# A change to a kernel

A Trainium2 kernel in Tile. Each change is traced through the code before it is run; then its result is given, and at the end why.

## The inputs

From the reference program:

~~~python
D_MODEL = 1024
BATCH = 1
SEQ = 512
DEPTH = 2
GRID_W = 64
CTX_LEN = 256
N_HEADS = 8
HEAD_DIM = 64
V_DIM = 2 * HEAD_DIM
QK_W = N_HEADS * 2 * HEAD_DIM
ATTN_W = N_HEADS * V_DIM
Q_BLOCK = 128
ROPE_BASE = 10000.0
ROPE_AXIS_DIM = HEAD_DIM // 2
SSM_W = D_MODEL // 2
SSM_GROUP = 16
SSM_GROUPS = SSM_W // SSM_GROUP
SSM_STATE = 64
N_GROUPS = 4
EXPERTS_PER_GROUP = 8
N_EXPERTS = N_GROUPS * EXPERTS_PER_GROUP
TOP_K = 2
EXPERT_HIDDEN = D_MODEL // 2
MOE_BLOCK = 128
KVU_W = QK_W + ATTN_W + SSM_W
IN_W = KVU_W + QK_W + 2 * D_MODEL
ALPHA = (2.0 * DEPTH) ** 0.25
BETA = (8.0 * DEPTH) ** -0.25
LN_EPS = 1e-5
MOD_INIT = 0.5
kernel_name = 'hybrid_diffattn_s5_hmoe_prefix_trunk'
~~~

The reference program's inputs, by name, type and shape:

~~~text
x: float32 [1, 512, 1024]
c: float32 [1, 1024]
ctx: float32 [1, 256, 1024]
c_ctx: float32 [1024]
w_mod: float32 [2, 1024, 6144]
b_mod: float32 [2, 6144]
w_in: float32 [2, 1024, 5632]
lam_q1: float32 [2, 64]
lam_k1: float32 [2, 64]
lam_q2: float32 [2, 64]
lam_k2: float32 [2, 64]
subln_g: float32 [2, 128]
ssm_a_re: float32 [2, 2, 32, 64]
ssm_a_im: float32 [2, 2, 32, 64]
ssm_log_dt: float32 [2, 2, 32]
ssm_b_re: float32 [2, 2, 32, 64, 16]
ssm_b_im: float32 [2, 2, 32, 64, 16]
ssm_c_re: float32 [2, 2, 32, 16, 64]
ssm_c_im: float32 [2, 2, 32, 16, 64]
ssm_d: float32 [2, 512]
w_glu: float32 [2, 512, 512]
b_glu: float32 [2, 512]
w_pa: float32 [2, 1024, 1024]
w_ps: float32 [2, 512, 1024]
w_o: float32 [2, 1024, 1024]
ln1_g: float32 [2, 1024]
ln1_b: float32 [2, 1024]
router_g_w: float32 [2, 1024, 4]
router_g_b: float32 [2, 4]
router_e_w: float32 [2, 1024, 32]
router_e_b: float32 [2, 32]
moe_w1: float32 [2, 32, 1024, 512]
moe_w3: float32 [2, 32, 1024, 512]
moe_w2: float32 [2, 32, 512, 1024]
ln2_g: float32 [2, 1024]
ln2_b: float32 [2, 1024]
~~~

## The kernel

This version passes the check below. Parts that the changes do not touch are left out, as marked.

~~~python
import math
from contextlib import ExitStack
import numpy as np
import concourse.bass as bass
from concourse import mybir
F32 = mybir.dt.float32
F32R = mybir.dt.float32r
I32 = mybir.dt.int32
AF = mybir.ActivationFunctionType
ALU = mybir.AluOpType
AX = mybir.AxisListType
PSUM = bass.MemoryType.PSUM
DRAM = bass.MemoryType.DRAM
P = 128
D = 1024
LAT = 512
CTX = 256
TOK = LAT + CTX
DEPTH = 2
NH = 8
G = 32
NST = 64
GC = 16
STEP = 8
NBLK = TOK // STEP
NCTXB = CTX // STEP
NE = 32
FF = 512
LN_EPS = 1e-5
SMALL = 64
# ... lines 31 to 40 left out
def _layout(inp):
# ... lines 42 to 54 left out
    kq = [pairs(wk), pairs(wq), wv.reshape(DEPTH, D, 4, 256)]
    cols.append(np.stack(kq, axis=3).reshape(DEPTH, D, 12, 256))
# ... lines 57 to 107 left out
    rope = np.stack([np.tile(np.cos(ang), (4, 1)), np.tile(np.sin(ang), (4, 1))], axis=1)
# ... lines 109 to 112 left out
class Tags:
    def __init__(self, pool, bufs):
        self.p, self.bufs = pool, bufs
    def tile(self, shape, dtype, name, tag, bufs=None):
        return self.p.tile(shape, dtype, name=name, tag=tag, bufs=bufs or self.bufs[tag])
class Trunk:
    def __init__(self, ctx, tc, a):
# ... lines 120 to 122 left out
        self.cp = ctx.enter_context(tc.tile_pool(name="cp", reuse_waits="tile", bufs=1))
        self.dp = ctx.enter_context(tc.tile_pool(name="dp", reuse_waits="tile", bufs=1, space=DRAM))
# ... lines 125 to 129 left out
        self.ident, self.tri, self.sel2, self.eye16 = k[:, 0:128], k[:, 128:256], k[:, 256:258], k[:, 272:288]
        self.mhalf = cp.tile([P, 1], F32, name="mhalf")
        nc.vector.memset(self.mhalf, -0.5)
        self.ones = cp.tile([P, P], F32, name="ones")
# ... lines 134 to 146 left out
    def pool(self, es, name, bufs=1, **kw):
        if "space" not in kw:
            kw["reuse_waits"] = "tile"
        return es.enter_context(self.tc.tile_pool(name=name, bufs=bufs, **kw))
    def fill(self, n=1):
        while n and self.fillers:
            try:
                next(self.fillers[0])
                n -= 1
            except StopIteration:
                self.fillers.pop(0)
    def split(self, hi, lo, src, eng=None):
        nc = self.nc
        nc.scalar.activation(hi, src, AF.Copy)
        (eng or nc.gpsimd).tensor_tensor(lo, src, hi.bitcast(F32), op=ALU.subtract)
# ... lines 162 to 177 left out
    def mod_init(self, l0_only=False):
# ... lines 179 to 182 left out
        nc.scalar.activation(th, cr, AF.Tanh, scale=0.5)
# ... lines 184 to 188 left out
        for l in range(DEPTH):
            self.modc.append(cp.tile([P, 16, 2], F32, name=f"modc{l}"))
# ... lines 191 to 194 left out
    def mod_chunk(self, l, n):
        nc, a = self.nc, self.a
        raws = []
        for h in range(2):
            raw = self.wr.tile([P, 4, 256], F32, name="raw", tag="raw")
# ... lines 200 to 224 left out
    def make_hx(self, l):
        nc, a, pp = self.nc, self.a, self.pp
        self.hh = self.hp.tile([P, 8, TOK], F32R, name="hh")
        self.hl = self.hp.tile([P, 8, TOK], F32R, name="hl")
        xs = []
        for t in range(6):
            x = self.xp.tile([P, D], F32, name=f"x{t}", tag=f"x{t}")
            if l == 0:
                src = a["ctx"][t * P:(t + 1) * P] if t < 2 else a["x"][(t - 2) * P:(t - 1) * P]
            else:
                src = self.d_x[1][t * P:(t + 1) * P]
# ... lines 236 to 249 left out
    def w_chunk(self, src, pool=None, tag="w{}"):
        nc = self.nc
        hi, lo = [], []
        n = 256
        for h in range(src.shape[1] // 1024):
            raw = self.wr.tile([P, 4, 256], F32, name="raw", tag="raw")
            nc.sync.dma_start(raw.rearrange("p k c -> p (k c)"), src[:, h * 1024:(h + 1) * 1024])
            wh = (pool or self.wp).tile([P, 4, 256], F32R, name="wh", tag=tag.format("h", h))
            wl = (pool or self.wp).tile([P, 4, 256], F32R, name="wl", tag=tag.format("l", h))
            self.split(wh, wl, raw)
            hi += [wh[:, k] for k in range(4)]
            lo += [wl[:, k] for k in range(4)]
        return hi, lo
    def mm3(self, ps, lhs, rhs, first, last):
        nc = self.nc
        (ah, al), (bh, bl) = lhs, rhs
        nc.tensor.matmul(ps, ah, bh, start=first, stop=False)
        nc.tensor.matmul(ps, ah, bl, start=False, stop=False)
        nc.tensor.matmul(ps, al, bh, start=False, stop=last)
    def proj_t(self, ps, w, lo, hi):
        for k in range(8):
            self.mm3(ps, (w[0][k], w[1][k]), (self.hh[:, k, lo:hi], self.hl[:, k, lo:hi]), k == 0, k == 7)
# ... lines 272 to 275 left out
    def ssm_params(self, l):
# ... lines 277 to 281 left out
        are, aim, dt = t32("are"), t32("aim"), t32("dt")
# ... lines 283 to 293 left out
        v.tensor_tensor(er, are, dt, op=ALU.mult)
# ... lines 295 to 297 left out
        v.tensor_scalar(n, n, ROUND, None, ALU.subtract)
# ... lines 299 to 316 left out
        v.tensor_tensor(t1, are, are, op=ALU.mult)
        v.tensor_tensor(t2, aim, aim, op=ALU.mult)
        v.tensor_tensor(den, t1, t2, op=ALU.add)
        v.reciprocal(den, den)
        am = t32("am")
        v.tensor_scalar(am, pr[:, 1], 1.0, None, ALU.subtract)
        v.tensor_tensor(t1, am, are, op=ALU.mult)
# ... lines 324 to 328 left out
        v.tensor_tensor(fi, t1, t2, op=ALU.subtract)
        v.tensor_tensor(fi, fi, den, op=ALU.mult)
        q = tp.tile([P, 4, G], F32, name="q")
        def cmul(orr, oi, xr, xi, yr, yi, tmp, eng=v):
            eng.tensor_tensor(orr, xr, yr, op=ALU.mult)
            eng.tensor_tensor(tmp, xi, yi, op=ALU.mult)
            eng.tensor_tensor(orr, orr, tmp, op=ALU.subtract)
# ... lines 336 to 348 left out
        for i, t in enumerate((pr, pi)):
# ... lines 350 to 355 left out
            self.p9.append(p9)
            self.pw.append(pw)
# ... lines 358 to 366 left out
    def ssm_in(self, ch, eng):
        nc, pp, st = self.nc, self.pp, self.st
        g0 = 4 * ch
        W = [st.tile([P, 4, 8, GC], F32, name=f"W{i}", tag=f"W{i}", bufs=2) for i in range(2)]
        tmp = st.tile([P, 4, 8, GC], F32, name="Wt", tag="Wt" + ("v" if eng is nc.vector else "p"))
# ... lines 372 to 376 left out
        for i in range(2):
            ps = pp.tile([P, 512], F32, name="Bps", tag="s")
            for g in range(4):
                nc.tensor.transpose(ps[:, g * P:(g + 1) * P], W[i][:, g].rearrange("p s c -> p (s c)"), self.ident)
            b = st.tile([P, 4, P], F32, name=f"B{i}", tag=f"B{i}", bufs=8)
            nc.scalar.copy(b.rearrange("p g n -> p (g n)"), ps)
            B.append(b)
        return B
    def ssm_v(self, ch, B):
        nc, pp = self.nc, self.pp
        g0 = 4 * ch
        V = self.V
        for gg in range(2):
# ... lines 390 to 395 left out
            nc.scalar.copy(V[0:64, :, gs], pv[0:64])
            nc.vector.tensor_copy(V[64:128, :, gs, 0:NCTXB], pv[64:128, :, :, NCTXB - 1::-1])
            nc.vector.tensor_copy(V[64:128, :, gs, NCTXB:NBLK], pv[64:128, :, :, NBLK - 1:NCTXB - 1:-1])
    def ssm_scan(self, eng):
        st, V = self.st, self.V
        for i in range(1, NBLK):
            t1 = self.sp.tile([P, 2, G], F32, name="sc1", tag="sc1", bufs=2)
            t2 = self.sp.tile([P, 2, G], F32, name="sc2", tag="sc2", bufs=2)
            prev = V[:, :, :, i - 1]
            eng.tensor_tensor(t1, prev, self.A8r, op=ALU.mult)
            eng.tensor_tensor(t2, prev[:, ::-1], self.A8i, op=ALU.mult)
            eng.tensor_tensor(t1, t1, V[:, :, :, i], op=ALU.add)
            eng.tensor_tensor(V[:, :, :, i], t1, t2, op=ALU.add)
    def ssm_kern(self, ch, eng):
        nc, pp, st = self.nc, self.pp, self.st
        g0 = 4 * ch
        T = [st.tile([P, 4, 9, GC], F32, name=f"T{i}", tag=f"T{i}", bufs=2) for i in range(2)]
        tmp = st.tile([P, 4, 9, GC], F32, name="Tt", tag="Tt" + ("v" if eng is nc.vector else "p"))
# ... lines 414 to 416 left out
        self.cmul(T[0], T[1], x[0], x[1], y[0], y[1], tmp, eng)
        Gt = [st.tile([P, 4, 8, GC], F32, name=f"G{i}", tag=f"G{i}", bufs=self.gbufs) for i in range(2)]
        nc.scalar.copy(Gt[0][0:64], T[0][0:64, :, 1:9])
        nc.scalar.copy(Gt[0][64:128], T[0][64:128, :, 0:8])
        nc.scalar.activation(Gt[1][0:64], T[1][0:64, :, 1:9], AF.Copy, scale=-1.0)
        nc.scalar.activation(Gt[1][64:128], T[1][64:128, :, 0:8], AF.Copy, scale=-1.0)
        E = self.E
        for i in range(2):
            nc.vector.tensor_copy(E[i][0:64, :, 7:15], T[i][0:64, :, 0:8])
            nc.vector.tensor_copy(E[i][64:128, :, 0:8], T[i][64:128, :, 1:9])
# ... lines 427 to 432 left out
        nc.scalar.copy(L, ps[:, 0:240])
# ... lines 434 to 440 left out
    def ssm_out(self, ch, Gt, M, Yj):
        nc, pp, st = self.nc, self.pp, self.st
        g0 = 4 * ch
        X = st.tile([P, 2, 4, NBLK], F32, name="X", tag="X", bufs=2)
        V = self.V
        gs = slice(g0, g0 + 4)
        nc.gpsimd.memset(X[0:64, :, :, 0:1], 0.0)
        nc.gpsimd.memset(X[64:128, :, :, NCTXB - 1:NCTXB], 0.0)
        nc.scalar.copy(X[0:64, :, :, 1:NBLK], V[0:64, :, gs, 0:NBLK - 1])
        nc.vector.tensor_copy(X[64:128, :, :, 0:NCTXB - 1], V[64:128, :, gs, NCTXB - 2::-1])
        nc.vector.tensor_copy(X[64:128, :, :, NCTXB:NBLK], V[64:128, :, gs, NBLK - 2:NCTXB - 2:-1])
        ps = pp.tile([P, 512], F32, name="Yps", tag="s")
        for g in range(4):
            o = ps[0:NBLK, g * P:(g + 1) * P]
            nc.tensor.matmul(o, X[:, 0, g], Gt[0][:, g].rearrange("p s c -> p (s c)"), start=True, stop=False)
            nc.tensor.matmul(o, X[:, 1, g], Gt[1][:, g].rearrange("p s c -> p (s c)"), start=False, stop=False)
# ... lines 457 to 459 left out
    def gelu(self, y, t):
        nc = self.nc
        nc.scalar.activation(t, y, AF.Square)
        nc.gpsimd.tensor_scalar(t, t, 0.044715, 1.0, ALU.mult, ALU.add)
        nc.vector.tensor_tensor(t, t, y, op=ALU.mult)
        nc.scalar.activation(t, t, AF.Tanh, scale=GELU_C)
        nc.gpsimd.tensor_scalar(t, t, 0.5, 0.5, ALU.mult, ALU.add)
        nc.vector.tensor_tensor(y, y, t, op=ALU.mult)
    def u_proj(self, l):
        nc, pp = self.nc, self.pp
        for n in range(2):
            w = self.w_chunk(self.a["w_in"][l, n])
            for t in range(6):
                u = self.st.tile([P, 256], F32, name="u", tag="u", bufs=2)
                ps = pp.tile([P, 512], F32, name="ups", tag="pj")
                self.proj_r(ps[:, 0:256], w, t)
                nc.scalar.copy(u, ps[:, 0:256])
                nc.sync.dma_start(self.d_u[t * P:(t + 1) * P, n * 256:(n + 1) * 256], u)
    def u_turn(self, ch):
# ... lines 479 to 484 left out
        for g in range(4):
            nc.tensor.transpose(ps[:, g * NBLK:(g + 1) * NBLK], ug[:, g].rearrange("p s c -> p (s c)"), self.ident[0:NBLK, 0:NBLK])
        nc.vector.tensor_copy(self.U[:, 4 * ch:4 * ch + 4].rearrange("p g j -> p (g j)"), ps[:, 0:4 * NBLK])
    def mixers(self, l, own):
        nc, a, tc, pool = self.nc, self.a, self.tc, self.pool
        lo = self.segs(l)[0][0]
        with ExitStack() as es:
            self.pp = Tags(pool(es, "pp1", space=PSUM), {"pj": 3, "s": 3, "T": 1, "O": 1})
            self.mtags = "T", "O"
            self.gp = pool(es, "gp")
            with ExitStack() as e1:
                self.sp = pool(e1, "ssm_p")
                with ExitStack() as et:
                    self.spt = pool(et, "ssm_pt", side="right")
# ... lines 499 to 504 left out
                with ExitStack() as e2:
                    self.st = pool(e2, "ssm_t", side="right")
                    engs = [nc.gpsimd if ch in (2, 5, 7) else nc.vector for ch in range(8)]
                    B = [self.ssm_in(ch, engs[ch]) for ch in range(3)]
                    with ExitStack() as ex:
                        self.xp = pool(ex, "xp", side="right")
                        if own:
                            self.mod_init()
                            for n in range(8):
                                self.mod_chunk(l, n)
                        self.make_hx(l)
                    self.U = eu.tile([P, G, NBLK], F32, name="U")
                    self.V = pool(e1, "ssm_v").tile([P, 2, G, NBLK], F32, name="V")
                    self.u_proj(l)
                    self.fillers = [self.both(self.gates(l), self.mod_chunks(l, 8, 24 if own else 8))]
                    for ch in range(3, 8):
                        B.append(self.ssm_in(ch, engs[ch]))
                    self.fill(1)
                    for ch in range(8):
                        self.u_turn(ch)
                        self.ssm_v(ch, B[ch])
                        self.fill(ch % 2)
                self.st = st = pool(e1, "ssm_o", side="right")
                self.gbufs = 3
                self.E = [st.tile([P, 4, 15, GC], F32, name=f"E{i}") for i in range(2)]
                for t in self.E:
                    nc.gpsimd.memset(t, 0.0)
                K = [self.ssm_kern(ch, nc.gpsimd) for ch in range(2)]
                self.ssm_scan(nc.vector)
                K.append(self.ssm_kern(2, nc.gpsimd))
                self.fill(7)
                for ct in range(4):
                    Yj = st.tile([NBLK, 8, P], F32, name="Yj", tag="Yj")
                    for h in range(2):
                        ch = 2 * ct + h
                        if ch + 3 < 8:
                            K.append(self.ssm_kern(ch + 3, nc.gpsimd if ch == 2 else nc.vector))
                        self.ssm_out(ch, *K[ch], Yj[:, :, 64 * h:64 * h + 64])
                        self.fill(1)
                    y = st.tile([P, NBLK, 8], F32, name="y", tag="y")
                    for sh in range(2):
                        ps = self.pp.tile([P, 512], F32, name="ytp", tag="s")
                        for s in range(4):
                            nc.tensor.transpose(ps[:, s * NBLK:(s + 1) * NBLK], Yj[:, 4 * sh + s], self.ident[0:NBLK, 0:NBLK])
                        nc.scalar.copy(y[:, :, 4 * sh:4 * sh + 4].rearrange("p j s -> p s j"), ps[:, 0:4 * NBLK].rearrange("p (s j) -> p s j", s=4))
                    y = y.rearrange("p j s -> p (j s)")[:, lo:]
                    t = st.tile([P, TOK], F32, name="yt", tag="yt")
                    self.gelu(y, t[:, lo:])
                    nc.sync.dma_start(self.d_y[ct][:, lo:], y)
            self.glu(l)
    @staticmethod
    def both(a, b):
        for _ in a:
            next(b, None)
            yield
        yield from b
    def gates(self, l):
        nc, a = self.nc, self.a
        lo = self.segs(l)[0][0]
        for q, n4 in ((q, n4) for q in (1, 0) for n4 in range(4)):
            for n in range(2):
                w = self.w_pair(a["w_in"][l, 2 + 4 * q + n4][:, n * 1024:(n + 1) * 1024])
                g = self.gp.tile([P, TOK], F32, name="gt", tag="gt", bufs=1)
                for s0, s1 in self.segs(l):
                    ps = self.pp.tile([P, 512], F32, name="gps", tag="pj")
                    self.proj_t(ps[:, 0:s1 - s0], w, s0, s1)
                    nc.scalar.activation(g[:, s0:s1], ps[:, 0:s1 - s0], AF.Tanh, scale=0.5)
                nc.gpsimd.tensor_scalar(g[:, lo:], g[:, lo:], 0.5, 0.5, ALU.mult, ALU.add)
                nc.sync.dma_start(self.d_gate[q, 2 * n4 + n][:, lo:], g[:, lo:])
                yield
    def lam(self, l, lam_init):
        nc, ap = self.nc, self.ap
        r = ap.tile([P, 4, 64], F32, name="lamr")
        nc.scalar.dma_start(r.rearrange("p i d -> p (i d)"), self.a["lam"][l].rearrange("i d -> (i d)")[None, :].to_broadcast([P, 256]))
        e = ap.tile([P, 2], F32, name="lame")
        pr = ap.tile([P, 2, 64], F32, name="lamp")
        rr = r.rearrange("p (i t) d -> p i t d", t=2)
        nc.vector.tensor_tensor(pr, rr[:, :, 0], rr[:, :, 1], op=ALU.mult)
        nc.vector.tensor_reduce(e, pr, axis=AX.X, op=ALU.add)
        self.exp(ap, e)
# ... lines 585 to 737 stand in the diff
        t = pool.tile([P, D], F32, name=name, tag=tag or name)
        self.nc.sync.dma_start(t, src.to_broadcast([P, D]))
        return t
    def modrow(self, pool, l, v, sec, name, tag=None):
        return self.row(pool, name, self.d_mod[l][v:v + 1, sec * D:(sec + 1) * D], tag)
    def w_pair(self, src):
        nc = self.nc
        raw = self.wr.tile([P, 8, P], F32, name="raw", tag="raw")
        nc.sync.dma_start(raw.rearrange("p k c -> p (k c)"), src)
        wh = self.wp.tile([P, 8, P], F32R, name="wh", tag="wh")
        wl = self.wp.tile([P, 8, P], F32R, name="wl", tag="wl")
        self.split(wh, wl, raw)
        return [wh[:, k] for k in range(8)], [wl[:, k] for k in range(8)]
    def glu(self, l):
        nc, pp, a = self.nc, self.pp, self.a
        with ExitStack() as es:
            gq = self.pool(es, "gq")
            lo = self.segs(l)[0][0]
            b = gq.tile([P, 4], F32, name="bglu")
            nc.scalar.dma_start(b, a["b_glu"][l])
            nc.vector.tensor_scalar(b, b, 0.5, None, ALU.mult)
            gh, gl, sh, sl = (gq.tile([P, 4, TOK], F32R, name=n) for n in ("gh", "gl", "sh", "sl"))
            gs = []
            for ct in range(4):
                y = gq.tile([P, TOK], F32, name="gy", tag="gy", bufs=4)
                nc.sync.dma_start(y[:, lo:], self.d_y[ct][:, lo:])
                self.split(gh[:, ct, lo:], gl[:, ct, lo:], y[:, lo:], nc.vector)
                gs.append(y)
            for n2 in range(2):
                w = self.w_pair(a["w_glu"][l, n2])
                for n in range(2):
                    nn = 2 * n2 + n
                    t = gq.tile([P, TOK], F32, name="gs_", tag="gt_", bufs=2)
                    for s0, s1 in self.segs(l):
                        ps = pp.tile([P, 512], F32, name="glps", tag="pj")
                        for k in range(4):
                            self.mm3(ps[:, 0:s1 - s0], (w[0][4 * n + k], w[1][4 * n + k]), (gh[:, k, s0:s1], gl[:, k, s0:s1]), k == 0, k == 3)
                        nc.scalar.activation(t[:, s0:s1], ps[:, 0:s1 - s0], AF.Tanh, bias=b[:, nn:nn + 1], scale=0.5)
                    nc.gpsimd.tensor_scalar(t[:, lo:], t[:, lo:], 0.5, 0.5, ALU.mult, ALU.add)
                    nc.vector.tensor_tensor(t[:, lo:], t[:, lo:], gs[nn][:, lo:], op=ALU.mult)
                    self.split(sh[:, nn, lo:], sl[:, nn, lo:], t[:, lo:], nc.vector)
            for n in range(8):
                if n % 2 == 0:
                    w = self.w_pair(a["w_ps"][l, n // 2])
                    self.fill(1)
                g = gq.tile([P, TOK], F32, name="gs", tag="gs", bufs=2)
                nc.sync.dma_start(g[:, lo:], self.d_gate[1, n][:, lo:])
                for s0, s1 in self.segs(l):
                    ps = pp.tile([P, 512], F32, name="psps", tag="pj")
                    o = 4 * (n % 2)
                    for k in range(4):
                        self.mm3(ps[:, 0:s1 - s0], (w[0][o + k], w[1][o + k]), (sh[:, k, s0:s1], sl[:, k, s0:s1]), k == 0, k == 3)
                    nc.vector.tensor_tensor(g[:, s0:s1], g[:, s0:s1], ps[:, 0:s1 - s0], op=ALU.mult)
                nc.sync.dma_start(self.d_ms[n][:, lo:], g[:, lo:])
    def branches(self, l):
        nc, pp, a = self.nc, self.pp, self.a
        lo = self.segs(l)[0][0]
        with ExitStack() as es:
            bq = self.pool(es, "bq")
            ath, atl = self.ath, self.atl
            for n in range(8):
                w = self.w_pair(a["w_pa"][l, n])
                ga = bq.tile([P, TOK], F32, name="ga", tag="ga", bufs=2)
                ms = bq.tile([P, TOK], F32, name="ms", tag="ms", bufs=2)
                nc.sync.dma_start(ga[:, lo:], self.d_gate[0, n][:, lo:])
                nc.sync.dma_start(ms[:, lo:], self.d_ms[n][:, lo:])
                for s0, s1 in self.segs(l):
                    pa = pp.tile([P, 512], F32, name="paps", tag="pj")
                    for k in range(8):
                        self.mm3(pa[:, 0:s1 - s0], (w[0][k], w[1][k]), (ath[:, k, s0:s1], atl[:, k, s0:s1]), k == 0, k == 7)
                    nc.vector.tensor_tensor(ga[:, s0:s1], ga[:, s0:s1], pa[:, 0:s1 - s0], op=ALU.mult)
                nc.vector.tensor_tensor(ga[:, lo:], ga[:, lo:], ms[:, lo:], op=ALU.add)
                self.split(self.mh[:, n, lo:], self.ml[:, n, lo:], ga[:, lo:], nc.vector)
    def norm(self, pool, z, out):
        nc = self.nc
        st = pool.tile([P, 2, 6], F32, name="bst", tag="bst", bufs=2)
        for h in range(2):
# ... lines 815 to 821 left out
        nc.scalar.activation(out, z, AF.Identity, bias=r[:, 1:2], scale=r[:, 0:1])
    def out_proj(self, l, g1, w):
        nc, pp, a, op = self.nc, self.pp, self.a, self.op
        tiles = list(range(6) if l == 0 else range(2, 6))
        w = w + [self.w_chunk(a["w_o"][l, c], op, f"wo{c}" + "{}{}") for c in (2, 3)]
        z = {}
        def load(t):
            z[t] = op.tile([P, D], F32, name="z", tag="z", bufs=2)
            if l == 0:
                src = a["ctx"][t * P:(t + 1) * P] if t < 2 else a["x"][(t - 2) * P:(t - 1) * P]
            else:
                src = self.d_x[1][t * P:(t + 1) * P]
            nc.sync.dma_start(z[t], src)
# ... lines 835 to 843 left out
        for v in ((1, 0) if l == 0 else (0,)):
            gs[v] = self.modrow(op, l, v, 4, f"sc{v}")
# ... lines 846 to 853 left out
        def chunk(c, t):
            ps = pp.tile([P, 512], F32, name="ops", tag="pj")
            for k in range(8):
                self.mm3(ps[:, 0:256], (self.mh[:, k, t * P:(t + 1) * P], self.ml[:, k, t * P:(t + 1) * P]), (w[c][0][k], w[c][1][k]), k == 0, k == 7)
# ... lines 858 to 861 left out
        def finish(t):
# ... lines 863 to 873 left out
            lp = pp.tile([P, 512], F32, name="lps", tag="O")
            for k0 in (0, 4):
                T = pp.tile([P, 512], F32, name="hT", tag="T")
                for k in range(4):
                    nc.tensor.transpose(T[:, k * P:(k + 1) * P], h[:, (k0 + k) * P:(k0 + k + 1) * P], self.ident)
                hT = op.tile([P, 4, P], F32, name="hTs", tag="hTs", bufs=2)
                nc.scalar.copy(hT.rearrange("p k t -> p (k t)"), T)
                for k in range(4):
                    nc.tensor.matmul(lp[:, 0:36], hT[:, k], rw[:, k0 + k], start=k0 + k == 0, stop=k0 + k == 7)
# ... lines 883 to 886 left out
        for i, t in enumerate(tiles):
# ... lines 888 to 895 left out
    def merge(self, l, ea):
        with ExitStack() as es:
            self.pp = Tags(self.pool(es, "pp3", space=PSUM), {"pj": 4, "T": 2, "O": 2})
            wo = self.pool(es, "wo")
            mm = self.pool(es, "mm")
            self.mh = mm.tile([P, 8, TOK], F32R, name="mh")
            self.ml = mm.tile([P, 8, TOK], F32R, name="ml")
            self.branches(l)
            w = [self.w_chunk(self.a["w_o"][l, c], wo, f"wo{c}" + "{}{}") for c in range(2)]
            g1 = {v: self.modrow(wo, l, v, 2, f"g1{v}") for v in ((1, 0) if l == 0 else (0,))}
            ea.close()
            self.op = self.pool(es, "op", side="right")
            self.out_proj(l, g1, w)
    def dense(self, l, lam_init, alone=False):
        own = l == 0 or alone
        with ExitStack() as es, ExitStack() as ea, ExitStack() as eh:
            self.wr = self.pool(es, "wr", 2)
            self.wp = self.pool(es, "wp", 3)
            self.mp = self.pool(es, "mp", 1)
            self.hp = self.pool(eh, "hp", side="right")
            self.mixers(l, own)
            if l == 0:
                self.fillers.append(self.mod_chunks(1, 0, 24))
            self.attention(l, lam_init, eh, ea)
            self.merge(l, ea)
    def route(self, l):
        nc, pp, rp, rt = self.nc, self.pp, self.rp, self.rt
# ... lines 923 to 926 left out
        def tl(shape, name, pool=None, dt=F32):
            return (pool or rt).tile([P] + list(shape), dt, name=name)
        def first_max(vals, n, name, pool=None):
            m = tl([nt], name + "m", pool)
            v.tensor_reduce(m, vals, axis=AX.X, op=ALU.max)
# ... lines 932 to 935 left out
            v.tensor_reduce(mi, c, axis=AX.X, op=ALU.min)
# ... lines 937 to 941 left out
        es = tl([nt, 8], "es")
        v.tensor_reduce(es, t4.rearrange("p t g e -> p t e g"), axis=AX.X, op=ALU.add)
        m1, O1 = first_max(es, 8, "r1")
        es2 = tl([nt, 8], "es2")
        v.scalar_tensor_tensor(es2, O1, -3.0e38, es, ALU.mult, ALU.add)
        m2, O2 = first_max(es2, 8, "r2")
        E = []
        for i, O in enumerate((O1, O2)):
            e = tl([nt, 4, 8], f"E{i}")
            v.tensor_tensor(e, bc(G_[:, :, :, None], [P, nt, 4, 8]), bc(O[:, :, None, :], [P, nt, 4, 8]), op=ALU.mult)
            E.append(e.rearrange("p t g e -> p t (g e)"))
# ... lines 953 to 961 left out
        nc.tensor.matmul(pos[:, 0:n_], self.ones, Mc[:, 0:nt].rearrange("p t e -> p (t e)"), start=False, stop=True)
        cps = pp.tile([P, 512], F32, name="cps", tag="hs1")
        nc.tensor.matmul(cps[:, 0:NE], self.ones, Mc[:, nt], start=True, stop=True)
# ... lines 965 to 973 left out
        for i in range(2):
            v.tensor_tensor_scan(inc[:, i], bc(self.ones[:, 0:1], [P, NE]), R[:, 2 * i], 0.0, ALU.mult, ALU.add)
            v.tensor_tensor(R[:, 2 * i + 1], inc[:, i], R[:, 2 * i], op=ALU.subtract)
# ... lines 977 to 979 left out
        v.scalar_tensor_tensor(d, R[:, 1], float(P), base, ALU.mult, ALU.subtract)
# ... lines 981 to 985 left out
        for i in range(2):
            v.tensor_tensor(M, E[i], pb, op=ALU.mult)
            v.tensor_reduce(sl[:, i], M, axis=AX.X, op=ALU.add)
        hi, lo, tid = tl([2, nt], "hi"), tl([2, nt], "lo"), tl([nt], "tid")
        v.tensor_scalar(hi, sl, 0.5, 1.0 / P, ALU.add, ALU.mult)
        v.tensor_scalar(hi, hi, 0.5, ROUND, ALU.subtract, ALU.add)
        v.tensor_scalar(hi, hi, ROUND, None, ALU.subtract)
        v.scalar_tensor_tensor(lo, hi, -float(P), sl, ALU.mult, ALU.add)
# ... lines 994 to 996 left out
        for i in range(2):
            for t in range(nt):
                ol = rt.tile([P, P], F32, name="ol", tag="ol", bufs=2)
                oh = rt.tile([P, 2, nch], F32, name="ohi", tag="ohi", bufs=2)
                v.tensor_scalar(ol, self.iota, lo[:, i, t:t + 1], None, ALU.is_equal)
                v.tensor_scalar(oh[:, 0], self.iota[:, 0:nch], hi[:, i, t:t + 1], tid[:, t:t + 1], ALU.is_equal, ALU.mult)
                v.tensor_scalar(oh[:, 1], self.iota[:, 0:nch], hi[:, i, t:t + 1], -float((2 - i) * nt * P), ALU.is_equal, ALU.mult)
                nc.tensor.matmul(ip[:, 0:2 * nch], ol, oh.rearrange("p i n -> p (i n)"), start=i + t == 0, stop=i == 1 and t == nt - 1)
        self.idx = rp.tile([P, nch], I32, name="idx")
        self.odx = rp.tile([P, nch], I32, name="odx")
        fx = rt.tile([P, nch], F32, name="fx")
# ... lines 1008 to 1013 left out
        col = rt.tile([NE, 8], F32, name="col")
# ... lines 1015 to 1019 left out
        tab = rt.tile([NE, NE + 2 * nbig], F32, name="tab")
# ... lines 1021 to 1029 left out
        nc.tensor.matmul(tp[0:1, 0:NE + 2 * nbig], self.ones[0:NE, 0:1], tab, start=True, stop=True)
# ... lines 1031 to 1039 left out
        v.tensor_tensor(ge.rearrange("p (t g) -> p t g", g=4), lg[:, :, 0:4], bc(gm[:, :, None], [P, nt, 4]), op=ALU.subtract)
# ... lines 1041 to 1050 left out
    def experts(self, l):
        nc, tc, pp, a = self.nc, self.tc, self.pp, self.a
# ... lines 1053 to 1056 left out
        S = SMALL
        def load(i, hi, engines=None):
            kw = {} if engines is None else {"engines": engines}
            return nc.values_load(self.regs[0:1, i:i + 1], min_val=0, max_val=hi, skip_runtime_bounds_check_because=why, **kw)
        ns, nb, nm, npair = load(o, NE), load(o + 1, nbig), load(o + 2, NE), load(o + 3, nbig)
# ... lines 1062 to 1069 left out
        def weights(e, names):
            for n in names:
                k = 4 if n == "2" else 8
                src = a["moe_w" + n][l, bass.ds(e, 1)].rearrange("o (k p) f -> p (o k) f", p=P)
# ... lines 1074 to 1096 left out
        def turn_small(i):
            if i < NE:
                x, ident = xsmall(i)
# ... lines 1100 to 1111 left out
        class Small:
# ... lines 1113 to 1128 left out
            def turn(me):
                turn_small(me.i + 1)
                gather_small(me.i + 2)
# ... lines 1132 to 1147 left out
        class Big:
# ... lines 1149 to 1160 left out
            def turn(me):
                turn_big(me.i + 1)
                gather_big(me.i + 2)
# ... lines 1164 to 1181 left out
        def switch(i):
            if i < nbig:
                first = load(NE + nbig + i, 1)
                with tc.If(first > 0):
                    e = load(NE + i, NE - 1, [ET.SP])
                    for n in "132":
                        k = 4 if n == "2" else 8
                        src = a["moe_w" + n][l, bass.ds(e, 1)].rearrange("o (k p) f -> p (o k) f", p=P)
# ... lines 1190 to 1244 left out
        tiles = list(range(6)) if l == 0 else list(range(2, 6))
# ... lines 1246 to 1264 left out
    def moe(self, l, out):
        tc = self.tc
        with ExitStack() as es:
            self.rp = es.enter_context(tc.tile_pool(name="rp2", reuse_waits="tile", bufs=1))
            with ExitStack() as e2:
                self.pp = e2.enter_context(tc.tile_pool(name="ppm", reuse_waits="tile", bufs=1, space=PSUM))
                with tc.tile_pool(name="rt", reuse_waits="tile", bufs=1) as self.rt:
                    self.route(l)
                self.Ap = e2.enter_context(tc.tile_pool(name="Ap", bufs=1))
                self.wk = e2.enter_context(tc.tile_pool(name="wk", reuse_waits="tile", bufs=1))
# ... lines 1275 to 1278 left out
            with tc.tile_pool(name="cb", reuse_waits="tile", bufs=1) as self.cb:
                self.combine(l, out)
    def trunk(self, out):
        for l in range(DEPTH):
            lam_init = 0.8 - 0.6 * math.exp(-0.3 * l)
            with ExitStack() as es:
                tc = self.tc
                self.rp = es.enter_context(tc.tile_pool(name="rp", reuse_waits="tile", bufs=1))
# ... lines 1287 to 1305 left out
~~~

## The check

Each version is built for the chip and then run in the instruction-level simulator with its race detector on. The run must end, and the outputs must be finite and agree with the reference within bounds. A version can fail by a data race, a semaphore race, a deadlock, NaN or inf, wrong values, a read of memory that it has not written, or a refusal by the build. The simulator fills memory that was never written with NaN and refuses most reads of bytes that still belong to an earlier tile. Tile gives a tile its slot at its first write; tiles of one tag take their slots in the order in which the code first writes them, while other ready work may be reordered; a deadlock over slots is found when the kernel is built. The race detector takes semaphore waits and drains, with what follows from them, as order. Queue order serves between TensorE's matmuls and transposes, except in the row-tile case below; on another engine it does not order a compute instruction's write after an earlier compute instruction's read, whatever the distance. It also counts as data races, when nothing orders them, two engines on one PSUM bank and 32-partition quadrant, reads included; two matmuls from different row tiles of one tiling mode into one bank and quadrant; and two Pool instructions in which different Q7 cores both read or both write the same 16 partitions, the cores being counted from each operand's start partition. A wait on an engine's compute instruction covers its earlier compute instructions. Most reads of SBUF or PSUM bytes last written under another tensor's name are refused, padding included.

## Change 1, to the kernel above

~~~diff
--- before.py
+++ after.py
@@ -585,153 +585,230 @@
         self.lamc = ap.tile([P, 1], F32, name="lamc")
         nc.vector.tensor_tensor(self.lamc, e[:, 0:1], e[:, 1:2], op=ALU.subtract)
         nc.vector.tensor_scalar(self.lamc, self.lamc, lam_init, None, ALU.add)
-    def qk(self, l, j, which):
+    def w_load(self):
+        if self.wsrc:
+            raw = self.wr.tile([P, 1024], F32, name="raw", tag="raw")
+            self.nc.sync.dma_start(raw, self.wsrc.pop(0))
+            self.wraw.append(raw)
+    def w_split(self):
+        if self.wraw:
+            wh = self.wp.tile([P, 1024], F32R, name="wh", tag="wh")
+            wl = self.wp.tile([P, 1024], F32R, name="wl", tag="wl")
+            self.split(wh, wl, self.wraw.pop(0))
+            self.wready.append((wh, wl))
+            self.w_load()
+    def w_views(self, n):
+        wh, wl = self.wready.pop(0)
+        return [[t[:, i * n:(i + 1) * n] for i in range(1024 // n)] for t in (wh, wl)]
+    def group(self, l, j):
         nc, pp, bp = self.nc, self.pp, self.bp
-        q = which == "q"
-        src = self.a["w_in"][l, 10 + 3 * j + (1 if q else 0)]
-        sc = 0.125 if q else 1.0
-        lo = CTX if q and l == DEPTH - 1 else 0
-        hi = [bp.tile([P, TOK], F32R, name=f"fh{n}", tag=f"fh{n}", bufs=2) for n in range(2)]
-        lw = [bp.tile([P, TOK], F32R, name=f"fl{n}", tag=f"fl{n}", bufs=2) for n in range(2)]
         cos, sin = self.rope[:, 0], self.rope[:, 1]
-        f, t = ([bp.tile([P, LAT], F32, name=f"{m}{n}", tag=f"{m}{n}") for n in range(2)] for m in ("f", "rt"))
-        for n in range(2):
-            w = self.w_pair(src[:, n * 1024:(n + 1) * 1024])
-            p_ = pp.tile([P, 512], F32, name="qkps", tag="pj")
-            self.proj_t(p_, w, CTX, TOK)
-            nc.vector.scalar_tensor_tensor(f[n], p_, sc, cos, ALU.mult, ALU.mult)
-            nc.vector.scalar_tensor_tensor(t[1 - n], p_, sc, sin, ALU.mult, ALU.mult)
-            yield
-            if lo == 0:
-                p_ = pp.tile([P, 512], F32, name="qkpc", tag="pj")[:, 0:CTX]
-                self.proj_t(p_, w, 0, CTX)
-                nc.scalar.activation(hi[n][:, 0:CTX], p_, AF.Copy, scale=sc)
-                nc.vector.scalar_tensor_tensor(lw[n][:, 0:CTX], p_, sc, hi[n][:, 0:CTX].bitcast(F32), ALU.mult, ALU.subtract)
+        self.parts[j] = {}
+        for which in "kq":
+            sc = 0.125 if which == "q" else 1.0
+            lo = CTX if which == "q" and l == DEPTH - 1 else 0
+            hi = [bp.tile([P, TOK], F32R, name=f"fh{n}", tag=f"fh{n}", bufs=2) for n in range(2)]
+            lw = [bp.tile([P, TOK], F32R, name=f"fl{n}", tag=f"fl{n}", bufs=2) for n in range(2)]
+            f, t = ([bp.tile([P, LAT], F32, name=f"{m}{n}", tag=f"{m}{n}") for n in range(2)] for m in ("f", "rt"))
+            for n in range(2):
+                w = self.w_views(P)
+                p_ = pp.tile([P, 512], F32, name="qkps", tag="pj")
+                for k in range(8):
+                    self.mm3(p_, (w[0][k], w[1][k]), (self.hh[:, k, CTX:], self.hl[:, k, CTX:]), k == 0, k == 7)
+                    if k == 3:
+                        yield
+                self.w_split()
+                if which == "q" and n == 1:
+                    self.w_split()
                 yield
-        for n in range(2):
-            nc.gpsimd.tensor_tensor(f[n], f[n], t[n], op=ALU.subtract if n == 0 else ALU.add)
-            self.split(hi[n][:, CTX:], lw[n][:, CTX:], f[n], nc.vector if n else nc.gpsimd)
-        plan = [("Q", (hi[0], hi[1], lw[0], lw[1]))] if q else [("KH", hi + hi), ("KL", lw + lw)]
-        for h in range(2):
-            for name, src in plan:
-                t = bp.tile([P, 2, TOK], F32R, name=name, tag=name, bufs=2)
-                for m in range(2):
-                    i = 2 * h + m
-                    for b in range(4):
-                        nc.sync.dma_start(t[32 * b:32 * b + 32, m, lo:].bitcast(F32), src[b][32 * i:32 * i + 32, lo:].bitcast(F32))
-                self.heads[2 * j + h][name] = t
-    def vproj(self, l, j):
-        nc, pp, bp = self.nc, self.pp, self.bp
-        w = self.w_chunk(self.a["w_in"][l, 12 + 3 * j])
+                nc.vector.scalar_tensor_tensor(f[n], p_, sc, cos, ALU.mult, ALU.mult)
+                nc.vector.scalar_tensor_tensor(t[1 - n], p_, sc, sin, ALU.mult, ALU.mult)
+                if lo == 0:
+                    p_ = pp.tile([P, 512], F32, name="qkpc", tag="pj")[:, 0:CTX]
+                    self.proj_t(p_, w, 0, CTX)
+                    yield
+                    nc.scalar.activation(hi[n][:, 0:CTX], p_, AF.Copy, scale=sc)
+                    nc.vector.scalar_tensor_tensor(lw[n][:, 0:CTX], p_, sc, hi[n][:, 0:CTX].bitcast(F32), ALU.mult, ALU.subtract)
+            for n in range(2):
+                nc.gpsimd.tensor_tensor(f[n], f[n], t[n], op=ALU.subtract if n == 0 else ALU.add)
+                self.split(hi[n][:, CTX:], lw[n][:, CTX:], f[n], nc.vector if n else nc.gpsimd)
+            self.parts[j][which] = hi, lw
+        w = [a + b for a, b in zip(self.w_views(256), self.w_views(256))]
         v = [[bp.tile([P, 6, P], F32R, name=n, tag=n, bufs=3) for n in ("vh", "vl")] for h in range(2)]
+        self.parts[j]["v"] = v
         for t in range(6):
             ps = pp.tile([P, 512], F32, name="vps", tag="pj")
             self.proj_r(ps[:, 0:256], w, t)
+            if t == 1:
+                self.w_split()
+            yield
             for h in range(2):
                 self.split(v[h][0][:, t], v[h][1][:, t], ps[:, h * P:(h + 1) * P], nc.vector)
-            yield
-        for h in range(2):
-            self.heads[2 * j + h]["V"] = v[h]
-    def group(self, l, j):
-        yield from self.qk(l, j, "k")
-        yield from self.qk(l, j, "q")
-        yield from self.vproj(l, j)
-    def attend(self, h, t0, nk):
-        nc, pp, bp = self.nc, self.pp, self.bp
-        KH, KL, Q, (vh, vl) = (self.heads[h][n] for n in ("KH", "KL", "Q", "V"))
-        nkey = nk * P
-        ah = bp.tile([P, 6, 256], F32R, name="ah", tag="ah")
-        al = bp.tile([P, 6, 256], F32R, name="al", tag="al")
-        for s in range(2):
-            q0 = t0 + s * P
-            pm, rz = [], []
+    def stack(self, l, h):
+        nc, bp = self.nc, self.bp
+        (kh, kl), (qh, ql) = (self.parts[h // 2][n] for n in "kq")
+        lo = CTX if l == DEPTH - 1 else 0
+        out = []
+        for name, src, lo in (("KH", kh + kh, 0), ("KL", kl + kl, 0), ("Q", qh + ql, lo)):
+            t = bp.tile([P, 2, TOK], F32R, name=name, tag=name, bufs=2)
             for m in range(2):
-                S = pp.tile([P, 1024], F32, name="S", tag="S")
-                for c0 in range(0, nkey, 512):
-                    c1 = min(c0 + 512, nkey)
-                    nc.tensor.matmul(S[:, c0:c1], Q[:, m, q0:q0 + P], KH[:, m, c0:c1], start=True, stop=False)
-                    nc.tensor.matmul(S[:, c0:c1], Q[:, m, q0:q0 + P], KL[:, m, c0:c1], start=False, stop=True)
-                nm = bp.tile([P, 1], F32, name="nm", tag="nm", bufs=4)
-                nc.vector.tensor_reduce(nm, S[:, 0:nkey], axis=AX.X, op=ALU.max, negate=True)
-                p_ = bp.tile([P, TOK], F32, name=f"p{m}", tag=f"p{m}", bufs=2)
-                z = bp.tile([P, 1], F32, name="z", tag="z", bufs=4)
-                nc.scalar.activation(p_[:, 0:nkey], S[:, 0:nkey], AF.Exp, bias=nm, accum_out=z)
-                r = bp.tile([P, 1], F32, name="rz", tag="rz", bufs=4)
-                nc.vector.reciprocal(r, z)
-                pm.append(p_[:, 0:nkey])
-                rz.append(r)
-            nc.vector.tensor_tensor(rz[1], rz[1], self.lamc, op=ALU.mult)
-            nc.vector.tensor_scalar(pm[1], pm[1], rz[1], None, ALU.mult)
-            nc.vector.scalar_tensor_tensor(pm[0], pm[0], rz[0], pm[1], ALU.mult, ALU.subtract)
-            for k0 in range(0, nk, 4):
-                k1 = min(k0 + 4, nk)
-                T = pp.tile([P, 512], F32, name="T", tag="T" if k0 == 0 else "pj")
-                for k in range(k0, k1):
-                    nc.tensor.transpose(T[:, (k - k0) * P:(k - k0 + 1) * P], pm[0][:, k * P:(k + 1) * P], self.ident)
-                Tv = T[:, 0:(k1 - k0) * P].rearrange("p (k q) -> p k q", q=P)
-                self.split(ah[:, k0:k1, s * P:(s + 1) * P], al[:, k0:k1, s * P:(s + 1) * P], Tv, nc.vector)
-            yield
-        O = pp.tile([P, 512], F32, name="O", tag="O")
-        for k in range(nk):
-            self.mm3(O[:, 0:256], (vh[:, k], vl[:, k]), (ah[:, k], al[:, k]), k == 0, k == nk - 1)
-        o = bp.tile([P, 256], F32, name="o", tag="o")
-        sq = bp.tile([P, 256], F32, name="sq", tag="sq")
-        nc.scalar.copy(o, O[:, 0:256])
-        nc.scalar.activation(sq, O[:, 0:256], AF.Square)
+                i = 2 * (h % 2) + m
+                for b in range(4):
+                    nc.sync.dma_start(t[32 * b:32 * b + 32, m, lo:].bitcast(F32), src[b][32 * i:32 * i + 32, lo:].bitcast(F32))
+            out.append(t)
+        self.heads[h] = out
+    def attention(self, l, lam_init, eh, ea):
+        nc, a = self.nc, self.a
+        with ExitStack() as es:
+            pp = self.pp = Tags(self.pool(es, "pp2", space=PSUM), {"pj": 2, "S": 2, "T": 1, "O": 1})
+            self.mtags = "pj", "pj"
+            bp = self.bp = self.ap = self.pool(es, "bp")
+            self.rope = bp.tile([P, 2, LAT], F32, name="rope")
+            nc.sync.dma_start(self.rope, a["rope"])
+            self.lam(l, lam_init)
+            sub = bp.tile([P, 1], F32, name="sub")
+            nc.scalar.dma_start(sub, a["subln"][l])
+            nc.vector.tensor_scalar(sub, sub, 1.0 - lam_init, None, ALU.mult)
+            es.enter_context(self.tc.manual_schedule())
+            self.heads, self.parts = {}, {}
+            self.wsrc = [a["w_in"][l, 10 + 3 * j + c][:, n * 1024:(n + 1) * 1024] for j in range(4) for c in (0, 1, 2) for n in range(2)]
+            self.wraw, self.wready = [], []
+            self.w_load()
+            self.w_load()
+            self.w_split()
+            for _ in self.group(l, 0):
+                pass
+            self.stack(l, 0)
+            self.stack(l, 1)
+            units = []
+            for h in range(NH):
+                for t0, nk in ((CTX, 6), (CTX + 256, 6)) + (((0, 2),) if l < DEPTH - 1 else ()):
+                    pair = {"h": h, "t0": t0, "nk": nk}
+                    units += [(pair, 0), (pair, 1)]
+            per = len(units) // 4
+            more, quota = None, 0
+            prev = done = None
+            for u, (p, s) in enumerate(units + [(None, 0)] * 3):
+                j, i = divmod(u, per)
+                if i == 0:
+                    for _ in more or ():
+                        pass
+                    if j == 3:
+                        eh.close()
+                        at = self.pool(ea, "at", side="right")
+                        self.ath, self.atl = (at.tile([P, 8, TOK], F32R, name=n) for n in ("ath", "atl"))
+                    more = self.group(l, j + 1) if j < 3 else self.heads_back(l) if j == 3 else iter(())
+                half, nq = per // 2, 12 if l == 0 else 10
+                if j >= 3:
+                    steps = 2
+                elif i < half:
+                    steps = (i + 1) * nq // half - i * nq // half
+                else:
+                    k = i - half
+                    steps = 5 * k // (half - 1) - 5 * (k - 1) // (half - 1) if k else 0
+                cur = self.scores(p, s) if p else None
+                if done:
+                    self.values(done)
+                if steps > 0:
+                    next(more, None)
+                if cur:
+                    self.soften(cur)
+                if done:
+                    self.norm1(done)
+                if prev:
+                    self.turn(prev, cur)
+                for _ in range(steps - 1):
+                    next(more, None)
+                if j >= 3:
+                    self.fill(2)
+                if done:
+                    self.norm2(done, sub)
+                done = prev["pair"] if prev and prev["s"] == 1 else None
+                prev = cur
+                if p and s == 1 and p is units[(p["h"] + 1) * per // 2 - 1][0] and p["h"] + 2 < NH:
+                    while "q" not in self.parts[p["h"] // 2 + 1]:
+                        next(more)
+                    self.stack(l, p["h"] + 2)
+            while self.fillers:
+                self.fill(1)
+    def scores(self, p, s):
+        nc, bp = self.nc, self.bp
+        KH, KL, Q = self.heads[p["h"]]
+        q0, nkey = p["t0"] + s * P, p["nk"] * P
+        cur = {"pair": p, "s": s, "p": [], "z": [], "S": []}
+        for m in range(2):
+            S = self.pp.tile([P, 1024], F32, name="S", tag="S")
+            for c0 in range(0, nkey, 512):
+                c1 = min(c0 + 512, nkey)
+                nc.tensor.matmul(S[:, c0:c1], Q[:, m, q0:q0 + P], KH[:, m, c0:c1], start=True, stop=False)
+                nc.tensor.matmul(S[:, c0:c1], Q[:, m, q0:q0 + P], KL[:, m, c0:c1], start=False, stop=True)
+            nm = bp.tile([P, 1], F32, name="nm", tag="nm", bufs=4)
+            nc.vector.tensor_reduce(nm, S[:, 0:nkey], axis=AX.X, op=ALU.max, negate=True)
+            e = bp.tile([P, TOK], F32, name=f"p{m}", tag=f"p{m}", bufs=2 - m)
+            z = bp.tile([P, 1], F32, name="z", tag="z", bufs=4)
+            nc.scalar.activation(e[:, 0:nkey], S[:, 0:nkey], AF.Exp, bias=nm, accum_out=z)
+            cur["p"].append(e[:, 0:nkey])
+            cur["z"].append(z)
+            cur["S"].append(S)
+        return cur
+    def soften(self, cur):
+        nc, bp = self.nc, self.bp
+        (p0, p1), r = cur["p"], []
+        for m in range(2):
+            r.append(bp.tile([P, 1], F32, name="rz", tag="rz", bufs=4))
+            nc.vector.reciprocal(r[m], cur["z"][m])
+        nc.vector.tensor_tensor(r[1], r[1], self.lamc, op=ALU.mult)
+        nc.vector.tensor_scalar(p1, p1, r[1], None, ALU.mult)
+        nc.vector.scalar_tensor_tensor(p0, p0, r[0], p1, ALU.mult, ALU.subtract)
+    def turn(self, u, cur):
+        nc, bp, p, s = self.nc, self.bp, u["pair"], u["s"]
+        if s == 0:
+            p["ah"] = bp.tile([P, 6, 256], F32R, name="ah", tag="ah")
+            p["al"] = bp.tile([P, 6, 256], F32R, name="al", tag="al")
+        for k0 in range(0, p["nk"], 4):
+            k1 = min(k0 + 4, p["nk"])
+            if k0 == 0:
+                T = self.pp.tile([P, 512], F32, name="T", tag="T")
+            else:
+                T = u["S"][1][:, 768:1024] if cur is None else cur["S"][1][:, 768:1024]
+            for k in range(k0, k1):
+                nc.tensor.transpose(T[:, (k - k0) * P:(k - k0 + 1) * P], u["p"][0][:, k * P:(k + 1) * P], self.ident)
+            Tv = T[:, 0:(k1 - k0) * P].rearrange("p (k q) -> p k q", q=P)
+            self.split(p["ah"][:, k0:k1, s * P:(s + 1) * P], p["al"][:, k0:k1, s * P:(s + 1) * P], Tv, nc.vector)
+    def values(self, p):
+        nc, bp = self.nc, self.bp
+        vh, vl = self.parts[p["h"] // 2]["v"][p["h"] % 2]
+        O = p["O"] = self.pp.tile([P, 512], F32, name="O", tag="O")
+        for k in range(p["nk"]):
+            self.mm3(O[:, 0:256], (vh[:, k], vl[:, k]), (p["ah"][:, k], p["al"][:, k]), k == 0, k == p["nk"] - 1)
+        p["o"] = bp.tile([P, 256], F32, name="o", tag="o")
+        p["sq"] = bp.tile([P, 256], F32, name="sq", tag="sq")
+        nc.scalar.copy(p["o"], O[:, 0:256])
+        nc.scalar.activation(p["sq"], O[:, 0:256], AF.Square)
+    def norm1(self, p):
+        nc, O, sq = self.nc, p["O"], p["sq"]
         for i in range(2):
             nc.tensor.matmul(O[:, 256 + i:257 + i], sq[:, i * P:(i + 1) * P], self.ones[:, 0:1], start=True, stop=True)
-        r = bp.tile([P, 2], F32, name="hr", tag="hr", bufs=2)
+        r = self.bp.tile([P, 2], F32, name="hr", tag="hr", bufs=2)
         nc.vector.tensor_scalar(r, O[:, 256:258], 1.0 / P, LN_EPS, ALU.mult, ALU.add)
         nc.gpsimd.tensor_tensor(r, r, bc(self.mhalf, [P, 2]), op=ALU.pow)
         for i in range(2):
             nc.gpsimd.tensor_scalar(sq[:, i * P:(i + 1) * P], self.ident, r[:, i:i + 1], 1.0, ALU.mult, ALU.mult)
-        nc.tensor.matmul(O[:, 256:512], self.ones, sq, start=True, stop=True)
-        nc.vector.scalar_tensor_tensor(o, o, self.sub, O[:, 256:512], ALU.mult, ALU.mult)
+    def norm2(self, p, sub):
+        nc, O, o, h, t0 = self.nc, p["O"], p["o"], p["h"], p["t0"]
+        nc.tensor.matmul(O[:, 256:512], self.ones, p["sq"], start=True, stop=True)
+        nc.vector.scalar_tensor_tensor(o, o, sub, O[:, 256:512], ALU.mult, ALU.mult)
         if h < 6:
             nc.sync.dma_start(self.d_o[h][:, t0:t0 + 256], o)
         else:
             self.split(self.ath[:, h, t0:t0 + 256], self.atl[:, h, t0:t0 + 256], o)
-    def attention(self, l, lam_init, eh, ea):
-        with ExitStack() as es:
-            self.pp = Tags(self.pool(es, "pp2", space=PSUM), {"pj": 2, "S": 2, "T": 1, "O": 1})
-            self.mtags = "pj", "pj"
-            self.bp = self.pool(es, "bp")
-            self.ap = self.bp
-            self.rope = self.bp.tile([P, 2, LAT], F32, name="rope")
-            self.nc.sync.dma_start(self.rope, self.a["rope"])
-            self.lam(l, lam_init)
-            self.sub = self.bp.tile([P, 1], F32, name="sub")
-            self.nc.scalar.dma_start(self.sub, self.a["subln"][l])
-            self.nc.vector.tensor_scalar(self.sub, self.sub, 1.0 - lam_init, None, ALU.mult)
-            self.heads = [{} for h in range(NH)]
-            for _ in self.group(l, 0):
-                pass
-            for j in range(4):
-                if j == 3:
-                    eh.close()
-                    at = self.pool(ea, "at", side="right")
-                    self.ath, self.atl = (at.tile([P, 8, TOK], F32R, name=n) for n in ("ath", "atl"))
-                nxt = self.group(l, j + 1) if j < 3 else self.heads_back(l)
-                for h in (2 * j, 2 * j + 1):
-                    parts = [(CTX, 6), (CTX + 256, 6)]
-                    if l < DEPTH - 1:
-                        parts.append((0, 2))
-                    for i, p in enumerate(parts):
-                        for s, _ in enumerate(self.attend(h, *p)):
-                            next(nxt, None)
-                            if s == 0:
-                                self.fill(1 if j < 3 else 2)
-                for _ in nxt:
-                    pass
-            while self.fillers:
-                self.fill(1)
     def heads_back(self, l):
         lo = self.segs(l)[0][0]
         for h in range(6):
-            o = self.bp.tile([P, TOK], F32, name="oh", tag="p0", bufs=2)
+            o = self.bp.tile([P, TOK], F32, name="oh", tag="fh0", bufs=2)
             self.nc.sync.dma_start(o[:, lo:], self.d_o[h][:, lo:])
+            yield
             self.split(self.ath[:, h, lo:], self.atl[:, h, lo:], o[:, lo:])
-            yield
     def segs(self, l):
         return ((0, CTX), (CTX, TOK)) if l == 0 else ((CTX, TOK),)
     def row(self, pool, name, src, tag=None):
~~~

### Trace

1. Hunks in order.
 - `qk` and `vproj` go. `w_load`, `w_split` and `w_views` bring a weight queue over tags raw (2 bufs) and wh, wl (3 bufs each).
 - `group` has new yields; its tags are fh/fl (2), f/rt (1), vh/vl (3), pj.
 - `stack` copies K and Q by DMA into KH, KL, Q (2 each).
 - `attention` becomes one loop over half-pair units under `manual_schedule`.
 - `attend` splits into `scores`, `soften`, `turn`, `values`, `norm1`, `norm2`. p1 falls to 1 buf, and part of T moves into S columns 768:1024.
 - `heads_back` moves from tag p0 to fh0 and yields before its split.

2. Weight data. `wsrc` lists rows 10+3j+c for c=0,1,2, each in halves of 1024. The old code read k at 10+3j, q at 11+3j, v at 12+3j. `w_views(P)` gives 8 views each of hi and lo. For v, `a + b` over the zip joins 4+4 views of 256. Shapes and order match.

3. Does the queue run dry or need a fourth slot? Before group 0: two loads, one split, ready=1. k0 pops, splits w1; k1 pops, splits w2; q0 pops, splits w3; q1 pops w3, splits w4 and w5; v pops both; t==1 splits w6 for the next group. Every pop finds an entry. The tight place is q1: w3 is still read by `proj_t(p_, w, 0, CTX)` after the splits, so w3, w4, w5 are live. That is exactly three; w2's last read was q0's context projection. w6 takes w3's slot, free by then. w7 takes w4's slot after the t=5 projection. Splits total 25 for 24 sources; `if self.wraw` makes the last a no-op. raw never exceeds two, because the load follows the split that frees one.

4. vh has 3 slots and 2 tiles per group, so group j+1's second tile needs head 2j's slot. With an in-order issue, it is enough that its first write follows the last `values` of head 2j. Layer 0: per=12, half=6, two steps at each i=0..5, 12 in all. Yields in k and q: 3 per n, 12 in all. At i=5 the `while "q" not in` loop takes the 13th, which ends after the t=0 projection with no v written. i=6 has 0 steps. Head 2j's last pair is units 4 and 5; `turn` for unit 5 is at i=6 and `values(done)` opens i=7. The 14th next, with the first v writes, comes later in i=7. The order holds by program position.

5. Same for layer 1: per=8, half=4, nq=10. Steps 2,3,2,3 make 10; yields are 6 for k and 4 for q. The loop at i=3 takes the 11th. `values` for units 2 and 3 opens i=5, where k=1 gives one step: v is written after it. Steps at i=6 and 7 are 2 and 2, 16 in all, and the rest drains at the next i==0. Group j+2's first v tile needs head 2j+1's slot, whose last `values` is at i=1 of phase j+1, long before.

6. fh/fl: could group j+1's k overwrite group j's k before it is stacked? `stack(2j+1)` is called at the last unit of head 2j-1, at the end of phase j-1, and group j+1 starts at i=0 of phase j. Heads 0 and 1 are stacked up front. KH, KL, Q of head h+2 are written after `scores` of head h's last unit, in the same iteration. Both orders are right. Inside the `stack` loop, `lo` is rebound only after the tuple is built: K gets 0, Q the outer value; layer 1 reads Q only from 256 up.

7. Pair buffers. For a pair with units u and u+1, `turn` runs at u+1 and u+2, `values` at the start of u+3, and the next pair's `turn` with new ah/al later in u+3. One slot suffices. o, sq and O are opened by `values` and finished by `norm2` of the same iteration. p1 is consumed by `soften` before the next `scores`. p0 of u is read by `turn` at u+1, and a third p0 is written at u+2: two slots serve.

8. The new PSUM place. For k0=4, two transposes write columns 768:1024 of cur's S[1], in the bank of columns 512:1023. If cur has nk=6, the score groups there are closed and exp reads 512:768. A TensorE write beside that ScalarE read would be a bank collision, but it is an access to the same S tensor, where Tile tracks dependence by bank, so it waits. A cleared has_written bit loses no data, since no group is open there. With cur nk=2 the columns are merely unused. `split` reads only what the two transposes wrote. The next S[1] allocation is in later `scores`, after those reads. When cur is None, u's own S[1] is used and no later S tile exists.

9. Banks: pj 2 + S 2×2 + T 1 + O 1 = 8. `norm1` matmuls start=True in O's bank after columns 0:256 are complete; data there stays. Do groups left open across yields matter? The qkps group is open over the k==3 yield in its own pj bank, while the scores, transposes and values use S, T and O. Fillers, which use pj, run only at j>=3, after group 3 has drained.

10. heads_back: could it read d_o[5] before it is written? Head 5's last `norm2` is at i=1 of phase 3. Two steps per iteration load heads 0,1 at i=0, 2,3 at i=1, 4,5 at i=2. In code the load of head 5 follows the write. The split after the final yield runs by i=3. fh0's earlier readers are `stack(7)`, already issued.

11. Fillers and the closed hp pool: gates read hh. They have 16 yields; the mixers fill 1+4+7+8=20 times and glu four more, so gates end before attention. The mod chunks appended after the mixers in layer 0 finish in the `fill(2)` calls of phase 3. mod_chunk's body is mostly left out, so its tags cannot be checked.

12. Engines: gpsimd splits take SBUF sources (raw, f, o). Those with PSUM sources pass nc.vector. STT has one PSUM input. SBUF use falls by one p1 buffer. Epilogue: three extra trips give the last turn at N and the last values and norms at N+1.

13. Weighing: no slot cycle, early read or bank clash is found. The riskiest access is the transposition into cur's S[1] beside its exp, closed by the per-bank dependence on the same tile. Next is the v slot, closed by `values(done)` standing before `next(more, None)`. What remains is `manual_schedule` itself, whose behaviour with a pool opened inside it is not printed. A pass is forecast.

Verdict before the run: it passes the check (chance of passing: 82 in 100).

### Result

The version passed the check.

## Why change 1 passed

A near version deadlocked:

~~~text
DeadlockException: Deadlock detected!
Tile vh_5381 (needed by I-5457, InstActivation from kernel.py::160) is waiting for a slot of tag 'vh' (without tag= or offset=, a tile's tag is its name) of pool 'bp' (bufs=3); all of that tag's slots are held by vh_4592, vh_4594, vh_5379.
Tile raw_5488 (needed by I-5489, InstDMACopy from kernel.py::591) is waiting for a slot of tag 'raw' (without tag= or offset=, a tile's tag is its name) of pool 'wr' (bufs=2); all of that tag's slots are held by raw_5312, raw_5318.
If the tiles on a line above must be live at the same time, raise bufs= for their tag or give some of them another tag.
  line 1373, in kernel: with tile.TileContext(nc) as tc:
~~~

From that version to this one:

~~~diff
--- before.py
+++ after.py
@@ -699,11 +699,17 @@
                         self.ath, self.atl = (at.tile([P, 8, TOK], F32R, name=n) for n in ("ath", "atl"))
                     more = self.group(l, j + 1) if j < 3 else self.heads_back(l) if j == 3 else iter(())
-                steps = 2 if i < per // 2 else 1
-                if l and j < 3:
+                half, nq = per // 2, 12 if l == 0 else 10
+                if j >= 3:
                     steps = 2
+                elif i < half:
+                    steps = (i + 1) * nq // half - i * nq // half
+                else:
+                    k = i - half
+                    steps = 5 * k // (half - 1) - 5 * (k - 1) // (half - 1) if k else 0
                 cur = self.scores(p, s) if p else None
                 if done:
                     self.values(done)
-                next(more, None)
+                if steps > 0:
+                    next(more, None)
                 if cur:
                     self.soften(cur)
@@ -712,5 +718,5 @@
                 if prev:
                     self.turn(prev, cur)
-                if steps > 1:
+                for _ in range(steps - 1):
                     next(more, None)
                 if j >= 3:
~~~

The tightest place is tag `vh` with `bufs=3` and two tiles per group. Heads 0 and 1 hold two slots and head 2's tile takes the third, so head 3's first write needs head 0's slot. That slot is free only after head 0's last `self.values(done)`, which opens i=7 in layer 0. The thirteenth `next`, forced at i=5 by `while "q" not in`, stops after the first v projection, and the fourteenth performs the first v splits.

The near version gave i=6 one step, so the fourteenth `next` ran one iteration before that `values`. The message fits: `vh_5381`, needed by an `InstActivation`, waits while `vh_4592`, `vh_4594` and `vh_5379` hold the slots. They are by count heads 0, 1 and 2. The waiting `raw_5488` is likely a consequence of the same stall.

Now `if k else 0` gives zero steps at i=half, and `if steps > 0:` stops the formerly unconditional `next`. The first v splits therefore follow `self.values(done)` at i=7, or at i=5 in layer 1. The deciding rule comes from the message and the code: a tile needs a slot at its first write, and under `manual_schedule` the written order evidently stands on each engine, so a release cannot come first if it depends on work written behind that write on the same engine, as head 0's last `values` depended on `turn`'s splits in the near version.

On a chip. No chip run of this version is shown, and a pass in the simulator leaves that open.

The trace in hindsight. The forecast was right. Steps 4 and 5 decided it, counting the yields to the forced thirteenth in layer 0 and eleventh in layer 1, then the idle iteration before the v writes. Step 13 ranked the write into `cur["S"][1]` above the v slot, though the near run broke at the v slot. Step 11 left the body of `mod_chunk` open because its lines are left out, and step 13 left open the pool opened inside `manual_schedule`; the pass settles both for the build and simulator only. That the written order stands under `manual_schedule` was assumed in step 4, and the near deadlock supports it.

To carry over. When a hand-ordered pipeline paces a generator by steps per iteration, count to the `next` that first writes a tile needing a reused slot, forced catch-up calls included, and check that the slot's last reader is written earlier, in each layer's count.
